# A change to a kernel

A Trainium2 kernel in Tile. Each change is traced through the code before it is run; then its result is given, and at the end why.

## The inputs

From the reference program:

~~~python
D_MODEL = 1024
BATCH = 1
SEQ = 512
DEPTH = 1
CHUNK = 64
Q_BLOCK = 128
MIX_WIDTH = D_MODEL
CONV_CH = MIX_WIDTH // 2
CONV_K = 31
N_HEADS = 8
V_HEAD_DIM = (MIX_WIDTH - CONV_CH) // N_HEADS
QK_NOPE_DIM = 64
QK_ROPE_DIM = 32
QK_HEAD_DIM = QK_NOPE_DIM + QK_ROPE_DIM
Q_LORA_RANK = D_MODEL // 4
KV_LORA_RANK = D_MODEL // 8
ROPE_THETA = 10000.0
IN_WIDTH = 2 * CONV_CH + Q_LORA_RANK + KV_LORA_RANK + QK_ROPE_DIM
N_GROUPS = 4
EXPERTS_PER_GROUP = 8
N_EXPERTS = N_GROUPS * EXPERTS_PER_GROUP
TOP_K = 2
D_EXPERT = D_MODEL // 4
EPS = 1e-6
kernel_name = "hybrid_conv_mla_hmoe_block"
_drawn_inputs = setup_inputs
def setup_inputs(seed: int = 0) -> dict:
    key = jax.random.key(seed)
    ks = jax.random.split(key, 32)
    f32 = jnp.float32
    def nrm(k, shape, scale):
        return jax.random.normal(k, shape, f32) * scale
    def gain(k, n):
        return 1.0 + 0.01 * jax.random.normal(k, (DEPTH, n), f32)
    positions = (jax.random.randint(ks[2], (BATCH, 1), 0, 4096, dtype=jnp.int32)
                 + jnp.arange(SEQ, dtype=jnp.int32)[None, :])
    return {
        "x": nrm(ks[0], (BATCH, SEQ, D_MODEL), 1.0),
        "c": nrm(ks[1], (BATCH, D_MODEL), 1.0),
        "positions": positions,
        "w_ada": nrm(ks[3], (DEPTH, D_MODEL, 6 * D_MODEL), 0.5 * D_MODEL ** -0.5),
        "b_ada": nrm(ks[4], (DEPTH, 6 * D_MODEL), 0.01),
        "norm_mix": gain(ks[5], D_MODEL),
        "w_in": nrm(ks[6], (DEPTH, D_MODEL, IN_WIDTH), D_MODEL ** -0.5),
        "conv_w": nrm(ks[7], (DEPTH, CONV_K, CONV_CH), CONV_K ** -0.5),
        "conv_b": nrm(ks[8], (DEPTH, CONV_CH), 0.01),
        "conv_ln_g": gain(ks[9], CONV_CH),
        "conv_ln_b": nrm(ks[10], (DEPTH, CONV_CH), 0.01),
        "q_a_norm": gain(ks[11], Q_LORA_RANK),
        "w_q_b": nrm(ks[12], (DEPTH, Q_LORA_RANK, N_HEADS * QK_HEAD_DIM), Q_LORA_RANK ** -0.5),
        "kv_a_norm": gain(ks[13], KV_LORA_RANK),
        "w_kv_b": nrm(ks[14], (DEPTH, KV_LORA_RANK, N_HEADS * (QK_NOPE_DIM + V_HEAD_DIM)), KV_LORA_RANK ** -0.5),
        "q_norm": gain(ks[15], QK_HEAD_DIM),
        "k_norm": gain(ks[16], QK_HEAD_DIM),
        "w_out": nrm(ks[17], (DEPTH, MIX_WIDTH, D_MODEL), MIX_WIDTH ** -0.5),
        "norm_ffn": gain(ks[18], D_MODEL),
        "w_group": nrm(ks[19], (DEPTH, D_MODEL, N_GROUPS), D_MODEL ** -0.5),
        "b_group": nrm(ks[20], (DEPTH, N_GROUPS), 0.01),
        "w_expert": nrm(ks[21], (DEPTH, D_MODEL, N_EXPERTS), D_MODEL ** -0.5),
        "b_expert": nrm(ks[22], (DEPTH, N_EXPERTS), 0.01),
        "w_gate_e": nrm(ks[23], (DEPTH, N_EXPERTS, D_MODEL, D_EXPERT), D_MODEL ** -0.5),
        "w_up_e": nrm(ks[24], (DEPTH, N_EXPERTS, D_MODEL, D_EXPERT), D_MODEL ** -0.5),
        "w_down_e": nrm(ks[25], (DEPTH, N_EXPERTS, D_EXPERT, D_MODEL), D_EXPERT ** -0.5),
    }
def setup_inputs(seed=0):
    import zlib
    import numpy as np
    out = dict(_drawn_inputs(seed))
    spreads = {}
    factors = {'b_ada': 5.422,
     'norm_mix': 8.0,
     'conv_b': 8.0,
     'conv_ln_g': 8.0,
     'conv_ln_b': 8.0,
     'q_a_norm': 8.0,
     'kv_a_norm': 8.0,
     'q_norm': 8.0,
     'k_norm': 8.0,
     'norm_ffn': 8.0,
     'b_group': 8.0,
     'b_expert': 8.0}
    for name, (base, spread) in spreads.items():
        noise = np.random.default_rng([zlib.crc32(name.encode()), seed]).standard_normal(out[name].shape)
        drawn = base * np.exp(spread * noise) if base else spread * noise
        out[name] = __import__('jax').numpy.asarray(drawn.astype(out[name].dtype))
    for name, factor in factors.items():
        out[name] = (out[name] * factor).astype(out[name].dtype)
    return out
~~~

## The kernel

This version passes the check below. Parts that the changes do not touch are left out, as marked.

~~~python
import math
from contextlib import ExitStack
from itertools import chain, islice
import numpy as np
import concourse.bass as bass
import concourse.tile as tile
from concourse import mybir
from concourse._compat import with_exitstack
from concourse.masks import make_identity
F32 = mybir.dt.float32
F32R = mybir.dt.float32r
BF16 = mybir.dt.bfloat16
I32 = mybir.dt.int32
AF = mybir.ActivationFunctionType
OP = mybir.AluOpType
# ... lines 16 to 27 left out
EARLY = slice(0, 3), slice(24, 27)
NSTAT, NLONG = 6, 9
NSHORT = 32 - NSTAT - NLONG
CONV_POOL, CONV_PE = (1,), 3
@with_exitstack
def hybrid_block(ctx: ExitStack, tc: tile.TileContext, A, out, dbg=None, stop=None):
# ... lines 34 to 41 left out
            tc.cur_priority = self.p
        def __exit__(self, *a):
            tc.cur_priority = self.old
# ... lines 45 to 51 stand in the diff
    FQ = 0, 1
    F2, F3 = (1, 1, 1, 1), (1, 1, 1, 2)
    WARM = (2, 5, 4, 5, 1, 7)
# ... lines 55 to 58 left out
    REP_AT = 1
    nosync = mybir.DependencyInfo(mybir.DependencyClass.NoSync, mybir.DependencyReason.DATA)
    sync = mybir.DependencyInfo(mybir.DependencyClass.Sync, mybir.DependencyReason.DATA)
# ... lines 62 to 68 stand in the diff
    uid = [0]
    def nm(s):
        uid[0] += 1
# ... lines 72 to 74 left out
    def S(shape, dt=F32):
        return slots.tile(shape, dt, tag="s", name=nm("s"))
    def T(shape=(128, 512), dt=F32):
        return tmp.tile(list(shape), dt, tag="t", name=nm("t"))
    def small(w, dt=F32, bufs=4, tag=None):
        return tmp.tile([128, w], dt, tag=tag or f"sm{w}", name=nm("sm"), bufs=bufs)
    def acc(shape=(128, 512), dt=F32):
        return psum.tile(list(shape), dt, tag="acc", name=nm("acc"), bufs=4)
    def fb(shape=(128, 512), dt=F32):
        return psum.tile(list(shape), dt, tag="f", name=nm("f"), bufs=2)
    def tr(shape=(128, 512), dt=F32):
        return psum.tile(list(shape), dt, tag="tr", name=nm("tr"), bufs=2)
    def C(shape, dt=F32, name=None, uname=None):
        return const.tile(list(shape), dt, tag=name, name=uname or name)
    def mm3(o, lh, ll, rh, rl, start, stop):
        pe.matmul(o, lh, rh, start=start, stop=False)
        pe.matmul(o, lh, rl, start=False, stop=False)
        pe.matmul(o, ll, rh, start=False, stop=stop)
    sm = C([128, _NS], name="smalls")
# ... lines 94 to 101 left out
    def load_x():
        ts = []
        for i in range(2):
            xt = S([128, 2, 1024])
            for s in range(2):
                sp.dma_start(xt[:, s, :], xv[:, 2 * i + s, :])
            ts.append(xt)
# ... lines 109 to 113 left out
    def load_ada(q):
        f, n = ADA[q]
        if n == 1:
            both = S([128, 2, 8, 128])
        for v in (1, 0):
            t = both[:, v] if n == 1 else S([128, 8, 256])
            sp.dma_start(t, w_ada[:, :, v * 1024 + f * 128:v * 1024 + (f + n) * 128])
            ada_a[v, q] = t
    for q, (f, n) in enumerate(ADA):
        load_ada(q)
        if f % 2 == 0:
            win.append(W([128, 2, 672]))
# ... lines 126 to 130 left out
    ident = C([128, 128], name="ident")
    make_identity(nc, ident)
    ones = C([128, 128], name="ones")
    dve.memset(ones, 1.0)
    nhalf = C([128, 8], name="nhalf")
    dve.memset(nhalf, -0.5)
    rsx = C([128, 10], name="rsx")
    ssx = rsx[:, 4:8]
    sel = rsx[:, 8:10]
    G1 = C([128, 8], name="G1")
    H1 = C([128, 8], name="H1")
    dve.tensor_tensor(sel, ident[:, 0:65:64], ident[:, 32:97:64], op=OP.add)
    dve.scalar_tensor_tensor(G1, col("b_sca"), 1.0, col("nm"), op0=OP.add, op1=OP.mult)
    pos = C([128, 4], I32, name="pos")
    pool.dma_start(pos, A["positions"].rearrange("o (t p) -> p (o t)", p=128), allow_slow_non_contiguous=True)
    def mean_eps(ssq, n, scale, eps=EPS):
        t = small(n, tag=f"rs{n}")
# ... lines 148 to 153 left out
    cs = C([128, 8], name="cs")
    act.activation(cs, col("c"), AF.Silu)
    def crep(j):
        return cs[:, j:j + 1].to_broadcast([128, 32])
    xh = [C([128, 2, 1024], name="ud"[i], uname=f"xh{i}") for i in range(2)]
    def x_stats(tt):
        xt = xh[tt // 2][:, tt % 2, :]
        act.activation(xt, xrow(tt), AF.Square, accum_out=ssx[:, tt:tt + 1])
# ... lines 162 to 164 left out
    def ada_mm(q, bank=tr):
        n = 128 * ADA[q][1]
        p = bank()
        for r in range(4):
            for g in range(4):
                j = 2 * r + g % 2
                pe.matmul(p[32 * g:32 * g + 32, :n], crep(j), ada_a[1 - g // 2, q][:, j, :],
                          start=(r == 0), stop=(r == 3), tile_position=(0, 32 * g), skip_group_check=True)
        ada_s[q] = T()
        act.copy(ada_s[q][:, :n], p[:, :n])
    def ada_tr(q, bank=tr):
        p2 = bank()
        for i in range(ADA[q][1]):
            pe.matmul(p2[:, 2 * i:2 * i + 2], ada_s[q][:, 128 * i:128 * (i + 1)], sel, start=True, stop=True, skip_group_check=True)
# ... lines 179 to 182 left out
    hTh = [S([128, 4, 512], F32R) for _ in range(2)]
    hTl = [S([128, 4, 512], F32R) for _ in range(2)]
    whl = {}
    def w_chunk(j):
        q, jj = j // 2, j % 2
        if jj == 0:
            whl[q] = (S([128, 2, 672], F32R), S([128, 2, 672], F32R))
        wh, wl = whl[q]
        act.copy(wh[:, jj], win[q][:, jj])
        dve.tensor_tensor(wl[:, jj], win[q][:, jj], wh[:, jj].bitcast(F32), op=OP.subtract)
    def x_tr(j, pt, tts):
        for tt in tts:
            pe.transpose(pt[:, tt * 128:(tt + 1) * 128], xh[tt // 2][:, tt % 2, j * 128:(j + 1) * 128], ident)
    def h_part(j, pt):
        h = T()
        hh, hl = hTh[j // 4][:, j % 4, :], hTl[j // 4][:, j % 4, :]
        act.activation(hh, pt, AF.Identity, scale=G1[:, j:j + 1], bias=H1[:, j:j + 1])
        dve.tensor_scalar(h, pt, G1[:, j:j + 1], H1[:, j:j + 1], op0=OP.mult, op1=OP.add)
        dve.tensor_tensor(hl, h, hh.bitcast(F32), op=OP.subtract)
    def h_chunk(j):
        w_chunk(j)
        pt = tr()
        x_tr(j, pt, range(4))
        h_part(j, pt)
    def sweep1(j):
# ... lines 208 to 210 left out
        for a in range(2):
            cc = slice(a * 128, (a + 1) * 128)
            mm3(pcv[a], wh[:, jj, cc], wl[:, jj, cc], hh, hl, j == 0, j == 7)
            yield
        for tt in range(4):
            cc = slice(tt * 128, (tt + 1) * 128)
            mm3(pcc[tt][:, :416], hh[:, cc], hl[:, cc], wh[:, jj, 256:], wl[:, jj, 256:], j == 0, j == 7)
            yield
    def run(g, n=100):
        for _ in range(n):
            if next(g, 0) == 0:
                break
    cwh = C([128, 124], name="cwh")
    dve.tensor_scalar(cwh, col("cw"), 0.5, None, op0=OP.mult)
    dw = C([128, 4, 512], name="d", uname="dw")
    rp = S([128, 2048])
    u = S([128, 3, 542])
# ... lines 228 to 245 left out
        act.activation(th, pg, AF.Tanh, scale=0.5)
# ... lines 247 to 252 left out
        (ptaps.append(conv_taps_pool(t)) if t in CONV_POOL else taps.append(conv_taps(t)))
    def load_rep():
        rep.append(C([128, 4, 540], name="u", uname="rep"))
# ... lines 256 to 305 left out
    def rope_tables():
# ... lines 307 to 317 left out
        c1 = 6.28125
# ... lines 319 to 346 left out
    in_order.enter_context(tc.manual_schedule(engines={mybir.EngineType.PE, mybir.EngineType.DVE, mybir.EngineType.Activation}))
    pool_order.enter_context(tc.manual_schedule(engines={mybir.EngineType.Pool}))
# ... lines 349 to 359 left out
    for tt in range(3):
# ... lines 361 to 417 left out
    def load_next():
# ... lines 419 to 423 left out
        elif n < 20:
            part, hf = (n - 15) % 2, (n - 16) // 2
# ... lines 426 to 435 left out
    for tt in range(4):
# ... lines 437 to 442 left out
    for tt in range(4):
# ... lines 444 to 518 left out
    def fill(n=1):
# ... lines 520 to 529 left out
    def c_chunk(c):
        pt = tr()
        for tt in range(4):
# ... lines 533 to 535 left out
        act.activation(t, pt, AF.Copy, scale=g)
# ... lines 537 to 567 left out
    def conv_norm():
        p = fb()
        for t in range(4):
            pe.matmul(p[32 * t:32 * t + 32, :], ones[:, :32], dw[:, t, :], start=True, stop=True,
                      tile_position=(0, 32 * t), skip_group_check=True)
# ... lines 573 to 595 left out
        for tt in range(4):
# ... lines 597 to 626 left out
    def qkv_mm(tt, g):
# ... lines 628 to 669 left out
        act.copy(vt[:, tt, :], pvv)
        return qktok
    def qkv_tr(tt, qktok):
        cc = slice(tt * 128, (tt + 1) * 128)
        for name, tok, dst, g in (("q", qktok[:, 0], qT, "qg"), ("k", qktok[:, 1], kT, "kg")):
            for hh in range(2):
                pt = tr()
                for h in range(4):
                    pe.transpose(pt[:96, h * 128:(h + 1) * 128], tok[:, 4 * hh + h, :], ident)
                i = act.activation(dst[hh][:96, :, cc], pt[:96, :].rearrange("p (h n) -> p h n", h=4), AF.Copy,
                                   scale=col(g)[:96, :])
                mask_rows(dst[hh], (name, hh), i)
                yield i
# ... lines 683 to 688 left out
    for tt in range(4):
# ... lines 690 to 696 left out
        for i, _ in enumerate(qkv_tr(tt, tok)):
# ... lines 698 to 703 left out
    def split_wout(part, hf, hi, lo):
        w = wout[part, hf]
        h, l = who[part, hf] = S([128, 4, 512], F32R), S([128, 4, 512], F32R)
        for k in range(5):
# ... lines 708 to 711 left out
            yield
        load_next()
    po = {}
    def wout_part(tt, hf, ks, start=False, stop=False, cols=slice(0, 512), per=1):
        cc = slice(tt % 2 * 128, tt % 2 * 128 + 128)
        b = tt, hf, cols.start % 512
        if start:
            po[b] = acc()
        for i, (part, k) in enumerate(ks):
            h, l = who[part, hf]
# ... lines 722 to 724 left out
            if (i + 1) % per == 0:
                yield
    KA, KB, KC = [(1, k) for k in range(3)], [(0, k) for k in range(4)], [(1, 3)]
    yT[1] = [S([128, 2, 4, 256], F32R) for _ in range(2)]
    rec = C([128, 8, 4], name="rec")
    last_attn = [None]
    heads = {}
    def scores(h, qt):
        hh, hi = h // 4, h % 4
        if qt == 0:
            heads[h] = dict(rs=small(4, tag="rsum"), mx=small(4, tag="mx"), nb=small(4, tag="nb"), e={})
# ... lines 736 to 741 left out
        e = T()
# ... lines 743 to 745 left out
    def p_tr(h, qt):
        H = heads[h]
        if qt == 0:
            H["pT"] = S([128, 4, 512])
        p = tr()
        for kt in range(qt + 1):
            pe.transpose(p[:, kt * 128:(kt + 1) * 128], H["e"][qt][:, kt * 128:(kt + 1) * 128], ident)
        (dve.tensor_copy if qt in PCOPY else act.copy)(H["pT"][:, :qt + 1, qt * 128:(qt + 1) * 128],
# ... lines 754 to 756 left out
    def attn_out(hp):
        pr = tr()
        for qt in range(4):
            for i in range(2):
                pe.matmul(pr[64 * i:64 * i + 64, qt * 128:(qt + 1) * 128], rec[:, 2 * hp + i, qt:qt + 1].to_broadcast([128, 64]), ident,
                          start=True, stop=True, tile_position=(0, 64 * i), skip_group_check=True)
        rb = T()
        act.copy(rb, pr)
        o = acc()
        for kt in range(4):
            for i in range(2):
                h = 2 * hp + i
                last_attn[0] = pe.matmul(o[64 * i:64 * i + 64, kt * 128:], vt[:, kt, 64 * h:64 * h + 64],
                                         heads[h]["pT"][:, kt, kt * 128:], start=(kt == 0), stop=(kt == 3),
                                         tile_position=(0, 64 * i), skip_group_check=True)
        def finish():
            y = T()
# ... lines 774 to 778 left out
    assert [ORDER.count(k) for k in "els"] == [NSTAT // 2, NLONG // 2, NSHORT // 4]
    LAG = 2
    HI, LO, HI1, LO1 = dve.tensor_copy, pool, act.copy, dve
# ... lines 782 to 821 left out
    wd = A["w_down_e"][0].rearrange("e (p c) d -> e p c d", c=2)
    UE, ULONG, NQ = NSTAT // 2, NLONG // 2, NSHORT // 4
# ... lines 824 to 830 stand in the diff
    def load(key, n):
        e, part = key
        o = Wtile()
        o.room = room.pop(0)
        shape = [128, 2, 1024] if part == "d" else [128, 2, 4, 256]
        o.t = (W if o.room == "r" else S)(shape)
        if isinstance(e, int):
            pick = lambda w: w[e]
        else:
            if part == 0:
                reg_of[e] = sp.value_load(od[0:1, e[1]:e[1] + 1], min_val=0, max_val=31)
# ... lines 842 to 860 left out
    for kind in ORDER:
        n_ = sum(k[0] == kind for k in units)
        if kind == "e":
            u_ = n_, [r_.start + n_ for r_ in EARLY], 2
        elif kind == "l":
            u_ = UE + n_, [("p", P0 + 1 + 2 * n_ + i) for i in range(2)], 2
        elif kind == "s":
            u_ = UX + 1 + n_, [("p", Q0 + 1 + 4 * n_ + i) for i in range(4)], 4
        else:
            u_ = UX, [("p", P0), ("p", Q0)], "x"
        ks = [[(e, part) for e in u_[1]] for part in (0, 1, "d")]
        keys += sum(ks if units else [ks[0], ks[2], ks[1]], [])
        units.append((kind, *u_))
# ... lines 874 to 876 left out
    def loads_upto(n):
        while room and nxt[0] < min(n, len(keys)):
            m = LAST.get(keys[nxt[0]], 1)
            if len(room) < m:
                break
            load_keys(keys[nxt[0]:nxt[0] + m])
# ... lines 883 to 889 stand in the diff
            return C([128] + list(shape), dt, name=nm("r"))
# ... lines 891 to 897 stand in the diff
    pool.dma_start(wr[:, :, 0:4], A["w_group"][0].rearrange("(j p) n -> p j n", p=128))
    pool.dma_start(wr[:, :, 8:40], A["w_expert"][0].rearrange("(j p) n -> p j n", p=128))
# ... lines 900 to 902 left out
    gw = C([128, 2, 1024], name="d", uname="gw")
    ga, gf = gw[:, 0], gw[:, 1]
    for i in range(2):
        for hf in range(2):
            sp.dma_start(gw[:, i, 512 * hf:512 * hf + 512], rows[i][2 * i + hf:2 * i + hf + 1, :].to_broadcast([128, 512]))
    run(split_wout(0, 1, HI1, LO1))
    loads_upto(5)
    prb = tr()
    for j in range(8):
        pe.matmul(prb[:, :40], H2n[:, j:j + 1].to_broadcast([128, 128]), wr[:, j, :], start=(j == 0), stop=(j == 7))
    rbias = C([128, 40], name="rbias")
    dve.tensor_tensor(rbias, prb[:, :40], col("rb"), op=OP.add)
    wrg = wr
    dve.tensor_tensor(wrg, wr, G2n[:, :, None].to_broadcast([128, 8, 40]), op=OP.mult)
    def iota(o, pattern, base, cm=0):
        pool.iota(o, pattern=pattern, base=base, channel_multiplier=cm, allow_small_or_imprecise_dtypes=True)
# ... lines 919 to 931 stand in the diff
    dve.tensor_scalar(tokm, tokid, 1000.0, None, op0=OP.subtract)
    kbase, krow, junk, perm, enum = (R([32])[:32] for _ in range(5))
# ... lines 934 to 947 stand in the diff
    onesb = C([128, 128], BF16, name="onesb")
    dve.memset(onesb, 1.0)
    Mall = C([128, 4, 2, 32], BF16, name="Mall")
    val = R([16])
# ... lines 952 to 954 left out
    ridx = C([128, 8], I32, name="ridx")
    ss2 = R([4, 3])
    dve.memset(ss2, 0.0)
    rs2 = R([4])
    scat = []
    roots = []
    PARTS = {tt: [(0, 512), (512, 1024)] if tt < 3 else [(0, 512), (512, 768), (768, 1024)] for tt in range(4)}
    def x2_part(tt, i):
        xr = xrow(tt)
        c0, c1 = PARTS[tt][i]
        hs, ps = slice(c0, c1), slice(c0 % 512, (c1 - 1) % 512 + 1)
        m = T()[:, :c1 - c0]
        dve.tensor_tensor(m, po[tt, c0 // 512, ps.start][:, ps], ga[:, hs], op=OP.mult)
        dve.tensor_tensor(xr[:, hs], xr[:, hs], m, op=OP.add)
        jk = T()[:, :c1 - c0]
        act.activation(jk, xr[:, hs], AF.Square, accum_out=ss2[:, tt, i:i + 1])
        if c1 == 1024:
            st = small(1, tag="st", bufs=2)
            dve.tensor_reduce(st, ss2[:, tt, :], axis=AX.X, op=OP.add)
            roots.append(rstd(rs2[:, tt:tt + 1], st, 1, 1.0 / 1024))
    routed = {}
    plt = []
    def route(tt):
        xr = xrow(tt)
        xc = xr.rearrange("p (q j) -> p j q", j=8)
        if not plt:
            plt.append(fb([128, 4, 40]))
        pl = plt[0][:, tt, :]
        for c0, c1 in PARTS[tt]:
            js = range(c0 // 128, c1 // 128)
            pt = tr()
            for i, j in enumerate(js):
                pe.transpose(pt[:, i * 128:(i + 1) * 128], xr[:, j * 128:(j + 1) * 128], ident)
            xT = T()
            act.copy(xT[:, :c1 - c0], pt[:, :c1 - c0])
            yield
            for i, j in enumerate(js):
                pe.matmul(pl, xT[:, i * 128:(i + 1) * 128], wrg[:, j, :], start=(tt == 0 and j == 0), stop=(j == 7), skip_group_check=True)
            yield
        for hf in range(2):
            xp = T((128, 512))
            act.activation(xp.rearrange("p (j q) -> p j q", j=4), xc[:, 4 * hf:4 * hf + 4, :], AF.Copy, scale=rs2[:, tt:tt + 1])
            act.dma_start(xg[tt * 128:(tt + 1) * 128, 512 * hf:512 * hf + 512], xp)
        L = small(40, tag="L", bufs=4)
        dve.scalar_tensor_tensor(L, pl, rs2[:, tt:tt + 1], rbias, op0=OP.mult, op1=OP.add)
        m8 = small(8, tag="m8", bufs=8)
        i8 = small(8, mybir.dt.uint32, tag="i8", bufs=8)
        dve.max(m8, L[:, :8])
        dve.max_index(i8, m8, L[:, :8])
        pen = small(4, tag="pen", bufs=2)
        dve.tensor_tensor(pen, i4, i8[:, 0:1].to_broadcast([128, 4]), op=OP.not_equal)
        elm = small(32, tag="elm", bufs=2)
        dve.scalar_tensor_tensor(elm.rearrange("p (g e) -> p g e", e=8), pen[:, :, None].to_broadcast([128, 4, 8]), -1e30,
                                 L[:, 8:40].rearrange("p (g e) -> p g e", e=8), op0=OP.mult, op1=OP.add)
        e8 = small(8, tag="m8", bufs=8)
        j8 = small(8, mybir.dt.uint32, tag="i8", bufs=8)
        dve.max(e8, elm)
        dve.max_index(j8, e8, elm)
        M = Mall[:, tt]
        dve.tensor_tensor(M, i32[:, None, :].to_broadcast([128, 2, 32]), j8[:, 0:2, None].to_broadcast([128, 2, 32]), op=OP.is_equal)
        yield
        pk = tr()
# ... lines 1017 to 1019 left out
        if tt == 3:
            cnt.append(tr())
            for t in range(8):
                pe.matmul(cnt[0][:32, :32], onesb[:, :32], Mall[:, t // 2, t % 2, :], start=(t == 0), stop=(t == 7))
        mr = small(2, tag="mr", bufs=2)
        first_two = slice(EARLY[0].start, EARLY[1].start + 1, EARLY[1].start - EARLY[0].start)
        dve.tensor_tensor(mr, M[:, 0, first_two], M[:, 1, first_two], op=OP.add)
        dve.tensor_scalar(mr, mr, rs2[:, tt:tt + 1], None, op0=OP.mult)
        rh = R([2, 32])
        dve.tensor_scalar(rh, M, tokm[:, tt:tt + 1], None, op0=OP.mult)
        oh0[tt] = R([128]) if tt < 2 else small(128, tag="oh0", bufs=2)
        o = oh0[tt].rearrange("p (e q) -> p e q", e=2)
        i64b = i64[:, None, :].to_broadcast([128, 2, 64])
        dve.tensor_tensor(o, i64b, pk[:, first_two, None].to_broadcast([128, 2, 64]), op=OP.is_equal)
        dve.tensor_tensor(o, o, mr[:, :, None].to_broadcast([128, 2, 64]), op=OP.mult)
        rk = small(2, tag="rk", bufs=4)
# ... lines 1036 to 1043 stand in the diff
    def order_keys():
        dve.scalar_tensor_tensor(krow, cnt[0][:32, :32], 32.0, kbase, op0=OP.mult, op1=OP.add)
        dve.scalar_tensor_tensor(junk, krow, 1.0, ident[:32, :32], op0=OP.mult, op1=OP.mult, accum_out=kcol)
        dve.scalar_tensor_tensor(junk, krow, kcol, ones[:32, :32], op0=OP.is_gt, op1=OP.mult, accum_out=place_of)
        dve.tensor_scalar(enum, e32, place_of, ecol, op0=OP.is_equal, op1=OP.mult)
# ... lines 1049 to 1055 stand in the diff
        if not pg:
            pg.extend([acc(), acc()])
        for hf in range(2):
            pe.matmul(pg[hf], oh0[tt], xrow(tt)[:, 512 * hf:512 * hf + 512], start=(tt == 0), stop=(tt == 3), skip_group_check=True)
            yield
    pst = []
    def place(tt, o, r):
        if not pst:
            pst.append(fb())
# ... lines 1065 to 1090 stand in the diff
        for tt in range(4):
            L, m8, e8, j8, M, rh, rk, hot = routed[tt]
            dve.tensor_scalar(ng[:, tt, 0:1], m8[:, 0:1], -1.0, None, op0=OP.mult)
            dve.tensor_scalar(ng[:, tt, 1:2], e8[:, 0:1], -1.0, None, op0=OP.mult)
        for tt in range(4):
            L, m8, e8, j8, M, rh, rk, hot = routed[tt]
            jk3 = small(4, tag="jk3", bufs=2)
            act.activation(jk3, L[:, :4], AF.Exp, bias=ng[:, tt, 0:1], accum_out=gs[:, tt, 0:1])
            act.activation(gs[:, tt, 1:2], e8[:, 1:2], AF.Exp, bias=ng[:, tt, 1:2])
        den = R([4])
        dve.scalar_tensor_tensor(den, gs[:, :, 1], 1.0, gs[:, :, 0], op0=OP.add, op1=OP.mult)
        dve.reciprocal(valv[:, :, 0, 1], den)
        dve.tensor_tensor(valv[:, :, 1, 1], valv[:, :, 0, 1], gs[:, :, 1], op=OP.mult)
        ov = R([4, 2])
# ... lines 1105 to 1129 stand in the diff
                                            in_=valv[:, tt, k, :], in_offset=None, bounds_check=NROW - 1, oob_is_err=False)
                for o in scat:
                    tc.declare_no_dep(d.ins, o.ins, reason="rows of other tokens")
                scat.append(d)
    def steps(main, n, side, m):
# ... lines 1135 to 1140 stand in the diff
        todo.append((n, len(todo), f))
    for tt in range(4):
        step = lambda k=1, tt=tt: run(rs_[tt], k)
        places = lambda tt=tt: (place(tt, 0, routed[tt][5]), tt < 3 and by_expert(tt, 0, routed[tt][5]))
        n = 5 * tt + (5 if tt < 3 else 8)
        for d, f in ((0, lambda tt=tt: x2_part(tt, 0)), (D0, step), (D1, step)):
            at(n + d, f)
        if tt < 3:
            n = 31 + 8 * tt
# ... lines 1150 to 1160 stand in the diff
                 *[wout_part(tt, 1, KA + KC + KB, True, True) for tt in range(3)],
                 *[wout_part(3, 1, ks, ks[0][0] == 1, ks[0][0] == 0, slice(256 * i, 256 * i + 256), 2)
                   for ks in (KA + KC, KB) for i in range(2)])
# ... lines 1164 to 1173 left out
    sidx = C([128, 16], I32, name="sidx")
    first_rows = dve.tensor_scalar(sidx[:, :UE], pst[0][:, :UE], 1000.0, None, op0=OP.add)
    dve.tensor_scalar(sv[:, :UE, 0], pst[0][:, :UE], 1000.0, None, op0=OP.add)
# ... lines 1177 to 1187 stand in the diff
        dve.tensor_scalar(xn[:32, 4:5], place_of, Q0 - 0.5, 32.0, op0=OP.is_gt, op1=OP.mult)
        dve.tensor_scalar(xn[:32, 5:6], place_of, float(P0), -32.0, op0=OP.is_equal, op1=OP.mult)
        dve.tensor_tensor(xn[:32, 4:5], xn[:32, 4:5], xn[:32, 5:6], op=OP.add)
        dve.tensor_tensor(xn[:32, 0:1], nkey, xn[:32, 4:5], op=OP.add)
        dve.tensor_scalar(xe[:32], thr[:32], xn[:32, 0:1], None, op0=OP.is_lt)
        dve.tensor_reduce(xn[:32, 1:2], xe[:32], axis=AX.X, op=OP.add)
        xb = C([128, 2], BF16, name="xb")
        dve.tensor_copy(xb[:32], xn[:32, 1:2].to_broadcast([32, 2]))
        yield
        pcn2 = acc()
        pe.matmul(pcn2[:32, :2], ltri[:32, :32], xb[:32], start=True, stop=True)
        yield
        i24 = tokrow[:, :NOVER]
        dve.tensor_copy(xn[:32, 2:3], pcn2[:32, 0:1])
        dve.tensor_tensor(xn[:32, 3:4], xn[:32, 1:2], xn[:32, 2:3], op=OP.add)
        tab = R([2 * NOVER + 8])
        dve.memset(tab[:32], 0.0)
        dve.tensor_copy(tab[:32, 2 * NOVER:2 * NOVER + 1], xn[:32, 1:2])
        ta, tb = R([NOVER]), R([NOVER])
        dve.tensor_scalar(ta[:32], i24[:32], xn[:32, 2:3], None, op0=OP.is_ge)
        dve.scalar_tensor_tensor(ta[:32], i24[:32], xn[:32, 3:4], ta[:32], op0=OP.is_lt, op1=OP.mult)
        dve.tensor_scalar(tab[:32, 0:NOVER], ta[:32], ecol, None, op0=OP.mult)
        dve.tensor_scalar(tb[:32], i24[:32], xn[:32, 2:3], 64.0, op0=OP.subtract, op1=OP.mult)
        dve.tensor_scalar(xn[:32, 5:6], ecol, 512.0, 32.0 + 64.0 - NROW, op0=OP.mult, op1=OP.add)
        dve.tensor_tensor(xn[:32, 5:6], xn[:32, 5:6], xn[:32, 4:5], op=OP.subtract)
        dve.tensor_scalar(tb[:32], tb[:32], xn[:32, 5:6], None, op0=OP.add)
        dve.tensor_tensor(tab[:32, NOVER:2 * NOVER], tb[:32], ta[:32], op=OP.mult)
        yield
# ... lines 1216 to 1225 stand in the diff
    class Unit:
        def __init__(self, kind, tokf, gate, buf, weights, first=False):
# ... lines 1228 to 1236 stand in the diff
                for j in range(4):
                    pe.transpose(pt[:, j * n:(j + 1) * n], chunks[:n, 4 * hf + j, :], ident[:n, :n])
# ... lines 1239 to 1253 stand in the diff
            for j in range(8):
                if j == 4 and between:
                    between()
                for o_, w_, i in self.pieces:
                    w = self.weights(i, j // 4)
                    sl = slice(o_, o_ + w_)
                    pe.matmul(gu[sl, :], self.hg[:, j, sl], w.t[:, :, j % 4, :],
                              start=(j == 0), stop=(j == 7), tile_position=(0, o_), skip_group_check=True)
            sl = T()
            act.activation(sl[:n, :256], gu[:n, :256], AF.Silu)
            self.a = sl[:n, 256:].rearrange("p (c q) -> p c q", c=2)
            dve.tensor_tensor(self.a, sl[:n, :256].rearrange("p (q c) -> p c q", c=2), gu[:n, 256:].rearrange("p (q c) -> p c q", c=2),
                              op=OP.mult)
        def turn(self):
            n = self.n
            pt = tr()
            for c in range(2):
                pe.transpose(pt[:, n * c:n * c + n], self.a[:, c, :], ident[:n, :n])
            self.aT = T()
            act.copy(self.aT[:, :2 * n], pt[:, :2 * n])
        def down(self, eng=pool):
            n = self.n
            self.yhl = S([128, 2, 1024], F32R)
            for hf in range(2):
                hs = slice(512 * hf, 512 * hf + 512)
                o = acc()
                for c in range(2):
                    for o_, w_, i in self.pieces:
                        w = self.weights(i, "d")
                        pe.matmul(o[o_:o_ + w_, :], self.aT[:, n * c + o_:n * c + o_ + w_], w.t[:, c, hs],
                                  start=(c == 0), stop=(c == 1), tile_position=(0, o_), skip_group_check=True)
                yf = T()
                dve.scalar_tensor_tensor(yf[:n], o[:n], self.gate, gf[:n, hs], op0=OP.mult, op1=OP.mult)
# ... lines 1287 to 1299 stand in the diff
                    sp.dma_start(out[0, tt * 128:(tt + 1) * 128, 512 * hf:512 * hf + 512], xr)
                yield
    def table_rows(o, reg, n):
# ... lines 1303 to 1312 stand in the diff
            return
        _, pr_, es, kind = units[n_]
        buf = gb[:, n_ % 2, :]
        if n_:
            gather(sidx[:, pr_:pr_ + 1], buf, 128)
        rows_of[n_] = (kind, sv[:, pr_, 0:1], sv[:, pr_, 1:2], buf, lambda i, part: Wt[es[i], part],
                       n_ == 0)
    def start(n_):
# ... lines 1321 to 1326 stand in the diff
    fetch(0)
    fetch(1)
    loads_upto(len(keys))
    cur = start(0)
# ... lines 1331 to 1377 stand in the diff
        room += r_
        loads_upto(len(keys))
        prev, cur = cur, nxt_u
# ... lines 1381 to 1386 stand in the diff
            o = Wtile()
            o.t = W([128, 2, 1024] if part == "d" else [128, 2, 4, 256])
# ... lines 1389 to 1396 left out
        ot_ = small(2, tag="ovt", bufs=2)
        oix = small(1, I32, tag="ovi", bufs=2)
        table_rows(ot_[:64], pool.value_load(oi[0:1, NOVER + k:NOVER + k + 1], min_val=0, max_val=NROW - 64), 64)
        dve.tensor_copy(oix[:64], ot_[:64, 0:1])
        buf = gb[:, 0, :]
        gather(oix[:64], buf[:64], 64)
        u_ = Unit(1, ot_[:64, 0:1], ot_[:64, 1:2], buf, lambda i, part: Wo[part])
        u_.complete()
# ... lines 1405 to 1411 stand in the diff
            over_body(k)
            if k < NOVER - 1:
# ... lines 1414 to 1418 left out
def pack(inputs):
# ... lines 1420 to 1424 left out
    nat = lambda v: np.ascontiguousarray(v.reshape(-1, 128).T)
# ... lines 1426 to 1466 left out
    a.update(pack(inputs))
    return a
# ... lines 1469 to 1475 stand in the diff
        args[name] = nc.dram_tensor(f"in_{name}_dram", a.shape, mybir.dt.from_np(a.dtype), kind="ExternalInput").ap()
    out = nc.dram_tensor("out_0_dram", (1, 512, 1024), F32, kind="ExternalOutput").ap()
# ... lines 1478 to 1481 left out
~~~

## The check

Each version is built for the chip and then run in the instruction-level simulator with its race detector on. The run must end, and the outputs must be finite and agree with the reference within bounds. A version can fail by a data race, a semaphore race, a deadlock, NaN or inf, wrong values, a read of memory that it has not written, or a refusal by the build. The simulator fills memory that was never written with NaN and refuses most reads of bytes that still belong to an earlier tile. Tile gives a tile its slot at its first write; tiles of one tag take their slots in the order in which the code first writes them, while other ready work may be reordered; a deadlock over slots is found when the kernel is built.

## Change 1, to the kernel above

~~~diff
--- before.py
+++ after.py
@@ -45,7 +45,7 @@
     def dump(name, ap):
         if name in dbg:
             nc.gpsimd.dma_start(dbg[name], ap)
-    NW, NSL = 4, 17
+    NW, NSL = 4, 18
     RD = 0, 1
     TK, TQ = 1, 2
     PT = 0
@@ -62,7 +62,7 @@
     const = ctx.enter_context(tc.tile_pool(name="const", bufs=1))
     ring = ctx.enter_context(tc.tile_pool(name="ring", bufs=NW))
     slots = ctx.enter_context(tc.tile_pool(name="slots", bufs=NSL))
-    tmp = ctx.enter_context(tc.tile_pool(name="tmp", bufs=6))
+    tmp = ctx.enter_context(tc.tile_pool(name="tmp", bufs=7))
     psum = ctx.enter_context(tc.tile_pool(name="psum", bufs=1, space=PS))
     dram = ctx.enter_context(tc.tile_pool(name="dram", bufs=1, space=bass.MemoryType.DRAM))
     ctx.enter_context(tc.manual_schedule(engines={mybir.EngineType.SP}))
@@ -824,7 +824,7 @@
     UX = UE + ULONG
     UO = UX + 1 + NQ
     P0, Q0 = NSTAT, NSTAT + NLONG
-    room = ["r"] * 4 + ["s"] * 14
+    room = ["r"] * 4 + ["s"] * 15
     Wt, reg_of = {}, {}
     class Wtile:
         pass
@@ -883,7 +883,7 @@
             nxt[0] += m
     dve.scalar_tensor_tensor(G2, G2, 1.0, col("nf"), op0=OP.add, op1=OP.mult)
     dve.scalar_tensor_tensor(G2n, G2n, 1.0, col("nfn"), op0=OP.add, op1=OP.mult)
-    rt = C([128, 2160], name="u", uname="rt")
+    rt = C([128, 2416], name="u", uname="rt")
     rpos = [0]
     def R(shape, dt=F32):
         if dt != F32:
@@ -891,7 +891,7 @@
         n = int(np.prod(shape))
         o = rt[:, rpos[0]:rpos[0] + n]
         rpos[0] += (n + 7) // 8 * 8
-        assert rpos[0] <= 2160
+        assert rpos[0] <= 2416
         return o if len(shape) == 1 else o.rearrange("p (a b) -> p a b", b=shape[1])
     wr = R([8, 40])
     pool.memset(wr, 0.0)
@@ -919,13 +919,9 @@
     NROW = 32 * 512
     table = dram.tile([NROW, 2], F32, tag="table", name="table")
     xg = dram.tile([512, 1024], F32, tag="xg", name="xg")
-    tfill = T([128, NROW // 128, 2])
-    dve.memset(tfill[:, :, 0], 1000.0)
-    dve.memset(tfill[:, :, 1], 0.0)
-    fill = pool.dma_start(table.rearrange("(p a) b -> p a b", p=128), tfill)
     tokrow = R([512])
     iota(tokrow, [[1, 512]], 0)
-    i4, i32, i64 = tokrow[:, :4], tokrow[:, :32], tokrow[:, :64]
+    i4, i32, i64, i96 = (tokrow[:, :n] for n in (4, 32, 64, 96))
     tokid = R([4])
     iota(tokid, [[128, 4]], 0, 1)
     tokm = R([4])
@@ -934,14 +930,13 @@
     cols4 = R([8])
     kcol, place_of, ecol, nkey = (cols4[:32, i:i + 1] for i in range(4))
     sv = R([16, 2])
-    Vt = rt[:32, :128]
+    Vt = rt[:32, :192]
     i32, e32 = tokrow[:, :32], tokrow[:32, :32]
     iota(ecol, [[0, 1]], 0, 1)
     dve.tensor_scalar(kbase, e32, -1.0, 31.0, op0=OP.mult, op1=OP.add)
     for r_ in EARLY:
         dve.tensor_scalar(kbase[:, r_], e32[:, r_], -20000.0, 1e6, op0=OP.mult, op1=OP.add)
     od = C([32, 32], I32, name="od")
-    ox = C([32, 1], I32, name="ox")
     ltri = C([128, 128], BF16, name="ltri")
     pool.memset(ltri, 1.0)
     pool.affine_select(ltri, ltri, pattern=[[1, 128]], compare_op=OP.is_gt, fill=0.0, base=0, channel_multiplier=-1)
@@ -1036,8 +1031,8 @@
         for k in range(2):
             jk2 = small(32, tag="jk2", bufs=2)
             dve.scalar_tensor_tensor(jk2, M[:, k], 1.0, pk[:, :32], op0=OP.mult, op1=OP.mult, accum_out=rk[:, k:k + 1])
-        hot = R([2, 64])
-        dve.tensor_tensor(hot, i64b, rk[:, :, None].to_broadcast([128, 2, 64]), op=OP.is_equal)
+        hot = R([2, 96])
+        dve.tensor_tensor(hot, i96[:, None, :].to_broadcast([128, 2, 96]), rk[:, :, None].to_broadcast([128, 2, 96]), op=OP.is_equal)
         routed[tt] = L, m8, e8, j8, M, rh, rk, hot
         yield
     pg, oh0, cnt = [], {}, []
@@ -1049,7 +1044,6 @@
     def order_out():
         pe.matmul(cnt[0][:32, 128:160], ones[:32, :32], enum, start=False, stop=True, skip_group_check=True)
         dve.tensor_copy(od, cnt[0][:32, 128:160])
-        dve.tensor_scalar(ox, cnt[0][:32, 128 + P0:129 + P0], 512.0, 32.0, op0=OP.mult, op1=OP.add)
         dve.tensor_scalar(perm, e32, place_of, None, op0=OP.is_equal)
         dve.scalar_tensor_tensor(junk, cnt[0][:32, :32], 1.0, ident[:32, :32], op0=OP.mult, op1=OP.mult, accum_out=nkey)
     def first_unit(tt):
@@ -1065,26 +1059,25 @@
         hot = routed[tt][-1]
         for k in range(2):
             for h in range(2):
-                pe.matmul(pst[0][64 * h:64 * h + 64, o:o + UE], hot[:, k, :], r[:, k, EARLY[h]],
+                pe.matmul(pst[0][64 * h:64 * h + 64, o:o + UE], hot[:, k, :64], r[:, k, EARLY[h]],
                           start=(tt == 0 and k == 0 and o == 0), stop=(tt == 3 and k == 1), tile_position=(0, 64 * h),
                           skip_group_check=True)
     def by_expert(tt, o, r):
         hot = routed[tt][-1]
         for k in range(2):
-            pe.matmul(pst[0][:32, 128 + o:192 + o], r[:, k, :], hot[:, k, :], start=False, stop=(tt == 3 and k == 1),
+            pe.matmul(pst[0][:32, 128 + o:224 + o], r[:, k, :], hot[:, k, :], start=False, stop=(tt == 3 and k == 1),
                       tile_position=(0, 0), skip_group_check=True)
     def by_unit(o):
-        v = Vt[:, o:o + 64]
-        c = 256 + o
+        v = Vt[:, 96 * o:96 * o + 96]
+        c = 320 + 16 * o
+        def to(r0, n, c0, c1, v_, p):
+            pe.matmul(pst[0][r0:r0 + n, c + c0:c + c1], v_, p, start=False, stop=True, tile_position=(0, r0), skip_group_check=True)
         for h in range(2):
-            pe.matmul(pst[0][64 * h:64 * h + 64, c:c + ULONG], v, perm[:, P0 + 1 + h:Q0:2],
-                      start=False, stop=True, tile_position=(0, 64 * h), skip_group_check=True)
-        pe.matmul(pst[0][:64, c + ULONG:c + ULONG + 1], v, perm[:, P0:P0 + 1],
-                  start=False, stop=True, tile_position=(0, 0), skip_group_check=True)
+            to(64 * h, 64, 0, ULONG, v[:, :64], perm[:, P0 + 1 + h:Q0:2])
+        to(0, 64, ULONG, ULONG + 1, v[:, :64], perm[:, P0:P0 + 1])
+        to(64, 32, ULONG, ULONG + 1, v[:, 64:], perm[:, P0:P0 + 1])
         for i in range(4):
-            x_ = i < 2
-            pe.matmul(pst[0][32 * i:32 * i + 32, c + ULONG + x_:c + UO - UE], v[:, :32], perm[:, Q0 + 1 + i - 4 * (not x_)::4],
-                      start=False, stop=True, tile_position=(0, 32 * i), skip_group_check=True)
+            to(32 * i, 32, ULONG + (i < 3), UO - UE, v[:, :32], perm[:, Q0 + (i + 1) % 4::4] if i < 3 else perm[:, Q0::4])
     def gates():
         gs = R([4, 2])
         ng = R([4, 2])
@@ -1105,25 +1098,31 @@
         for tt in range(4):
             L, m8, e8, j8, M, rh, rk, hot = routed[tt]
             dve.tensor_tensor(rh, M, valv[:, tt, :, 1:2].to_broadcast([128, 2, 32]), op=OP.mult)
+        yield
+        for tt in range(4):
+            place(tt, 64, routed[tt][5])
+            by_expert(tt, 96, routed[tt][5])
+        dve.tensor_copy(sv[:, :UE, 1], pst[0][:, 64:64 + UE])
+        dve.tensor_copy(Vt[:, 96:], pst[0][:32, 224:320])
+        yield
+        by_unit(1)
+        dve.tensor_copy(sv[:, UE:UO, 1], pst[0][:, 336:336 + UO - UE])
+        for tt in range(4):
+            L, m8, e8, j8, M, rh, rk, hot = routed[tt]
             rx = ov[:, tt, :]
             dve.scalar_tensor_tensor(rx, j8[:, 0:2], 512.0, rk, op0=OP.mult, op1=OP.add)
             dve.tensor_scalar(rk, rk, 31.5, 1e6, op0=OP.is_lt, op1=OP.mult)
             dve.scalar_tensor_tensor(ridx[:, 2 * tt:2 * tt + 2], rx, 32.0, rk, op0=OP.subtract, op1=OP.add)
         yield
-        for tt in range(4):
-            place(tt, 64, routed[tt][5])
-            by_expert(tt, 64, routed[tt][5])
-        dve.tensor_copy(sv[:, :UE, 1], pst[0][:, 64:64 + UE])
-        dve.tensor_copy(Vt[:, 64:], pst[0][:32, 192:256])
-        yield
-        by_unit(64)
-        dve.tensor_copy(sv[:, UE:UO, 1], pst[0][:, 320:320 + UO - UE])
-        yield
     def rows_by_unit():
         by_unit(0)
-        dve.tensor_scalar(sidx[:, UE:UO], pst[0][:, 256:256 + UO - UE], 1000.0, None, op0=OP.add)
-        dve.tensor_scalar(sv[:, UE:UO, 0], pst[0][:, 256:256 + UO - UE], 1000.0, None, op0=OP.add)
+        dve.tensor_scalar(sidx[:, UE:UO], pst[0][:, 320:320 + UO - UE], 1000.0, None, op0=OP.add)
+        dve.tensor_scalar(sv[:, UE:UO, 0], pst[0][:, 320:320 + UO - UE], 1000.0, None, op0=OP.add)
     def scatter():
+        tfill = T([128, NROW // 128, 2])
+        dve.memset(tfill[:, :, 0], 1000.0)
+        dve.memset(tfill[:, :, 1], 0.0)
+        pool.dma_start(table.rearrange("(p a) b -> p a b", p=128), tfill)
         for tt in range(4):
             for k in range(2):
                 d = pool.indirect_dma_start(out=table, out_offset=bass.IndirectOffsetOnAxis(ap=ridx[:, 2 * tt + k:2 * tt + k + 1], axis=0),
@@ -1135,6 +1134,8 @@
         for _ in range(m):
             run(main, n)
             run(side, 1)
+    gb = S([128, 2, 1024])
+    pool.memset(gb, 0.0)
     rs_ = [route(tt) for tt in range(4)]
     todo = []
     def at(n, f):
@@ -1150,11 +1151,14 @@
             for d, f in ((0, lambda tt=tt: x2_part(tt, 1)), (D0, step), (D1, lambda step=step: step(2)), (D2 if tt < 2 else 8.5, step),
                          (D3 if tt < 2 else 11.5, places)):
                 at(n + d, f)
+    def first_rows_out():
+        act.copy(gb[:, 0, :512], pg[0])
+        dve.tensor_copy(gb[:, 0, 512:], pg[1])
     rows0 = chain(*[first_unit(tt) for tt in range(3)])
     last_rows = first_unit(3)
     for n, f in ((53, lambda: x2_part(3, 1)), (53, lambda: run(rows0, 2)), (55, lambda: x2_part(3, 2)), (55.1, step),
                  (55.6, lambda: run(rows0, 1)), (55.8, step), (56, step), (56.1, lambda: run(rows0, 1)), (57, lambda: step(2)),
-                 (58, lambda: run(rows0, 2)), (60, step), (61, lambda: run(last_rows)), (62, places)):
+                 (58, lambda: run(rows0, 2)), (60, step), (61, lambda: (run(last_rows), first_rows_out())), (62, places)):
         at(n, f)
     todo.sort()
     main = chain(*[wout_part(tt, 0, (KB if tt < 3 else KA + KB) + KC, tt == 3, True) for tt in range(4)],
@@ -1177,11 +1181,11 @@
     order_keys()
     order_out()
     by_expert(3, 0, routed[3][5])
-    dve.tensor_copy(Vt[:, :64], pst[0][:32, 128:192])
+    dve.tensor_copy(Vt[:, :96], pst[0][:32, 128:224])
     NOVER = 24
     oi = C([128, 2 * NOVER + 8], I32, name="oi")
     def over_table():
-        rpos[0] = 128
+        rpos[0] = 192
         thr = R([8])
         iota(thr, [[64, 8]], 64)
         xe, xn = R([8]), R([6])
@@ -1216,10 +1220,8 @@
         pov = acc()
         pe.matmul(pov[:, :2 * NOVER + 8], ones[:32, :], tab[:32, :], start=True, stop=True)
         yield
-        ov = R([2 * NOVER + 1])
-        dve.tensor_copy(ov, pov[:, :2 * NOVER + 1])
-        dve.tensor_scalar(ov[:, NOVER:2 * NOVER], ov[:, NOVER:2 * NOVER], NROW - 64.0, None, op0=OP.add)
-        dve.tensor_copy(oi[:, :2 * NOVER + 1], ov)
+        dve.tensor_copy(oi[:, :2 * NOVER + 1], pov[:, :2 * NOVER + 1])
+        dve.tensor_scalar(oi[:, NOVER:2 * NOVER], pov[:, NOVER:2 * NOVER], NROW - 64.0, None, op0=OP.add)
     def gather(idx, buf, n):
         return pool.indirect_dma_start(out=buf, out_offset=None, in_=xg,
                                        in_offset=bass.IndirectOffsetOnAxis(ap=idx, axis=0), bounds_check=511, oob_is_err=False)
@@ -1228,9 +1230,6 @@
             self.pieces, self.gate, self.buf, self.weights = PIECES[kind], gate, buf, weights
             n = self.n = sum(self.pieces[-1][:2])
             self.hg = hg
-            if first:
-                act.copy(buf[:, :512], pg[0])
-                dve.tensor_copy(buf[:, 512:], pg[1])
             chunks = buf.rearrange("p (q j) -> p j q", j=8) if first else buf.rearrange("p (j q) -> p j q", j=8)
             for hf in range(2):
                 pt = tr()
@@ -1239,15 +1238,16 @@
                 if hf == 0:
                     for j in range(4):
                         act.activation(self.hg[:, j, :n], pt[:, j * n:(j + 1) * n], AF.Identity, scale=G2[:, j:j + 1], bias=H2[:, j:j + 1])
-            self.rest = pt, tokf
+            self.pt, self.tokf = pt, tokf
+        def one_hot(self):
+            self.ot = T((128, 512), F32R)
+            dve.tensor_scalar(self.ot[:self.n], tokrow[:self.n], self.tokf, None, op0=OP.is_equal)
         def complete(self):
-            pt, tokf = self.rest
+            pt = self.pt
             n = self.n
             h4 = self.hg[:, 4:, :n]
             dve.tensor_tensor(h4, pt[:, :4 * n].rearrange("p (j q) -> p j q", j=4), G2[:, 4:, None].to_broadcast([128, 4, n]), op=OP.mult)
             dve.tensor_tensor(h4, h4, H2[:, 4:, None].to_broadcast([128, 4, n]), op=OP.add)
-            self.ot = T((128, 512), F32R)
-            dve.tensor_scalar(self.ot[:n], tokrow[:n], tokf, None, op0=OP.is_equal)
         def gate_up(self, between=None):
             n = self.n
             gu = acc()
@@ -1287,13 +1287,16 @@
                 act.copy(self.yhl[:n, 0, hs], yf[:n])
                 eng.tensor_tensor(self.yhl[:n, 1, hs], yf[:n], self.yhl[:n, 0, hs].bitcast(F32), op=OP.subtract)
                 yield
-    def combine(u_, banks=None, store=False):
+    def combine(us, banks=None, store=False):
+        for u_ in us:
+            u_.one_hot()
         for hf in range(2):
             for tt in range(4):
                 o = banks[tt]() if banks else fb()
-                for k in range(2):
-                    pe.matmul(o, u_.ot[:u_.n, tt * 128:(tt + 1) * 128], u_.yhl[:u_.n, k, 512 * hf:512 * hf + 512],
-                              start=(k == 0), stop=(k == 1))
+                for m, u_ in enumerate(us):
+                    for k in range(2):
+                        pe.matmul(o, u_.ot[:u_.n, tt * 128:(tt + 1) * 128], u_.yhl[:u_.n, k, 512 * hf:512 * hf + 512],
+                                  start=(m == 0 and k == 0), stop=(m == len(us) - 1 and k == 1))
                 xr = xrow(tt)[:, 512 * hf:512 * hf + 512]
                 dve.tensor_tensor(xr, xr, o, op=OP.add)
                 if store:
@@ -1303,10 +1306,7 @@
         d = pool.dma_start(o, table[bass.ds(reg, n)])
         for o in scat:
             tc.add_manual_dep(d.ins, o.ins.name, sync, reason="table")
-    gb = S([128, 2, 1024])
     hg = ga.rearrange("p (j q) -> p j q", j=8)
-    clear = pool.memset(gb, 0.0)
-    tc.add_manual_dep(clear.ins, roots[-1].ins.name, nosync, reason="off the routing's way")
     rows_of = {}
     def fetch(n_):
         if n_ >= len(units):
@@ -1321,6 +1321,8 @@
         if n_ >= len(units):
             return None
         u_ = Unit(*rows_of[n_])
+        if n_ == 1:
+            rows_by_unit()
         fetch(n_ + 2)
         return u_
     pool_order.enter_context(tc.manual_schedule(engines={mybir.EngineType.Pool}))
@@ -1331,47 +1333,37 @@
     cur.complete()
     gate = gates()
     run(gate, 1)
-    comb, side, prev = iter(()), over_table(), None
-    xrows = small(2, tag="xrows", bufs=1)
+    comb, done, side, prev = iter(()), [], over_table(), None
     for n_ in range(len(units)):
         last = n_ == len(units) - 1
         if last:
             run(comb)
             run(prev.down())
-            comb = combine(prev)
-        cur.gate_up(lambda: (run(comb, 8 if last else 2), n_ or rows_by_unit()))
-        if n_ == 0:
-            run(gate, 1)
-            scatter()
-        run(comb, 2)
+            comb = combine([prev])
+        cur.gate_up(lambda: last and run(comb))
+        if n_ == 1:
+            run(gate)
         nxt_u = start(n_ + 1)
-        run(comb)
         if nxt_u:
             nxt_u.complete()
-        if n_ == 0:
-            run(gate)
         if last:
             cur.turn()
-            down, comb = cur.down(dve), combine(cur, (fb, fb, tr, tr), True)
+            down, comb = cur.down(dve), combine([cur], (fb, fb, tr, tr), True)
             for hf in range(2):
                 run(down, 1)
                 run(comb, 4)
             break
         if prev:
             run(prev.down())
-            comb = combine(prev)
+            done.append(prev)
+        cur.turn()
+        if len(done) == 2:
+            comb, done = combine(done), []
+        run(comb, 4)
+        if n_ > 1:
             run(side, 1)
-        cur.turn()
-        run(comb, 2)
-        if prev:
-            run(side, 1)
-        if n_ == 3:
-            table_rows(xrows[64:96], pool.value_load(ox[0:1, 0:1], min_val=0, max_val=NROW - 512 + 32), 32)
-        if n_ == 5:
-            dve.tensor_copy(sidx[64:96, UX:UX + 1], xrows[64:96, 0:1])
-            dve.tensor_copy(sv[64:96, UX, :], xrows[64:96])
         r_ = [Wt[e, part].room for part in (0, 1) for e in units[n_][2]]
-        if n_ < 2:
+        if n_ < 3:
             r_.remove("s")
         if n_:
             r_ += [Wt[e, "d"].room for e in units[n_ - 1][2]]
@@ -1381,6 +1373,8 @@
     pool_order.close()
     in_order.close()
     def over_body(k):
+        if k == 0:
+            scatter()
         reg = sp.value_load(oi[0:1, k:k + 1], min_val=0, max_val=31)
         Wo = {}
         for part in (0, 1, "d"):
@@ -1405,7 +1399,7 @@
         u_.gate_up()
         u_.turn()
         run(u_.down())
-        run(combine(u_))
+        run(combine([u_]))
     n_over = nc.values_load(oi[0:1, 2 * NOVER:2 * NOVER + 1], min_val=0, max_val=NOVER)
     def nest(k):
         with tc.If(n_over > k):
@@ -1469,7 +1463,7 @@
 def kernel(**inputs):
     import concourse.bacc as bacc
     from concourse.bass_utils import run_bass_kernel_spmd
-    nc = bacc.Bacc("TRN2", target_bir_lowering=False, num_devices=1)
+    nc = bacc.Bacc("TRN2", target_bir_lowering=False, num_devices=1, dynamic_dma_scratch_size=4096)
     arrays, args = {}, {}
     for name, a in arrays_of(inputs).items():
         arrays[f"in_{name}_dram"] = a
~~~

### Trace

1. The diff in order.
 - `NSL` 17 to 18, `tmp` bufs 6 to 7, `room` "s" 14 to 15.
 - `rt` 2160 to 2416 columns; `hot` [2,64] to [2,96]; `Vt` 128 to 192 columns.
 - Table fill moves into `scatter`; `ox` and `xrows` go.
 - `by_expert` writes pst columns 128+o to 224+o; `by_unit` writes at 320 and 336.
 - `gates` is reordered.
 - `gb` is allocated and cleared before the routes; `first_rows_out` copies `pg` at 61.
 - `over_table` restarts at 192 and drops `ov`.
 - `one_hot` is split from `complete`; `combine` takes a list.
 - The unit loop pairs combines; `scatter` runs in `over_body(0)`; DMA scratch becomes 4096.

2. Space. An "s" slot is 8 KiB (2·1024·4), a "t" slot 2 KiB, `rt` grows 256·4 = 1 KiB: 8192+2048+1024 = 11264 bytes. The Trainium skill's SBUF page gives 16 KiB per partition for descriptor scratch; at 4096 bytes it returns 12288. `ox` and `xrows` also go, so the net falls by at least 1024 bytes.

3. Is 4 KiB enough for descriptors? The DMA page gives 16 B descriptors and rings over 16 partitions per side: 16·4096/16 = 4096 per side, 256 per engine. The printed `w_expert` load has 128·8 = 1024 runs, about 64 per engine plus one. A gather has 128 rows, the fill 128 runs. These fit; left-out Pool DMAs cannot be counted.

4. Does `rt` hold? Four `hot` tiles grow by 64 columns each, 256 in all, the same as the bound. Printed offsets: `wr` 0..320, `tokrow` 320..832, `tokid` 832, `tokm` 840, five [32] tiles 848..1008, `cols4` 1008, `sv` 1016..1048, `val` from 1048. Left-out lines could only push later tiles higher.

5. `over_table` restarts at 192: thr 200, xe 208, xn 216, tab (56) 272, ta 296, tb 320. It stops exactly where `tokrow` starts; dropping the 56-column `ov` makes that true. `Vt` is 0..192, so the two do not meet. Is `val`, now read late by `scatter`, overwritten? It sits above 1048 and `ridx` is its own const tile, so both survive. `wr` is last read by the routes.

6. Do the R() calls in `gates` come after the reset? `gs`, `ng`, `den` and `ov` are all taken before the first yield, in `run(gate, 1)` before the loop. `over_table` first runs at n_=2, and `run(gate)` ends at n_=1. The order holds.

7. PSUM `pst`. `place` with tt=0, k=0, o=0 starts on partitions 0-63 and 64-127, clearing bits in all quadrants. Later columns: 64..66 by place, 128..223 and 224..319 by `by_expert`, 320..328 and 336..344 by `by_unit`. They are disjoint and end below 512. On the PSUM page, a write without the start flag overwrites where the bit is clear, and bits go per quadrant × column. Column c+4 gets rows 0-63 from `to(0,64,...)`, 64-95 from `to(64,32,...)`, 96-127 from i=3: one write per quadrant.

8. Shapes in `by_unit`. NSTAT=6, NLONG=9 give UE=3, ULONG=4, UX=7, NQ=17//4=4, UO=12, P0=6, Q0=15. h=0 takes perm 7,9,11,13 into four columns; h=1 takes 8,10,12,14. i=0,1,2 take 16.., 17.., 18.. step 4, four values into c+5..c+9. i=3 takes 15,19,23,27,31, five values into c+4..c+9. Unit s0 holds 16,17,18,19, which agrees; UX holds P0 and Q0. P0's ranks 64..95 come from `v[:, 64:]`, and `hot` now spans 96. This replaces the `ox` table read, with the overflow formula (P0 served 96) unchanged.

9. Readers of `sidx` and `sv`. fetch(2) at start(0) reads column 2, written by `first_rows`. fetch(3) comes at start(2), n_=1; `rows_by_unit` ran in start(1), n_=0, before it. Gates in `sv[..,1]` are first read by u0.down at n_=1, after that trip's `run(gate)`. `rh` is overwritten only after `by_expert(3, 0, ...)`, and `place(tt, 64, ...)` reads the new values.

10. `gb`. The Pool memset comes first in code, then `first_rows_out` after `run(last_rows)`, whose matmul has stop at tt=3. The rows0 runs total 2+1+1+2 = 6 = 3·2. Unit 0 reads `gb[:,0]`; fetch(2) overwrites it after the transposes are issued, a write-after-read that Tile tracks. Skipped out-of-range rows keep finite data.

11. Could early `gb` deadlock over slots? Live then: 2 x tiles, up to 8 `who`, 4 `yT`, one "s" weight from the first 5 keys, `gb`: 16 of 18. In the loop 15 rooms + `gb` + 2 x = 18. Trips 0, 1, 2 each remove one "s", leaving 12 rooms and 3 slots for `yhl`.

12. Pairing by hand. n_=1: u0.down. n_=2: u1.down, combine [u0,u1], four steps. n_=3: u2.down with u0,u1 live, three `yhl`; the remaining four steps then free two. n_=4: u3.down, next pair. n_=10: u9.down, pair [u8,u9], four steps. n_=11: `run(comb)`, then u10 alone, then u11. All twelve are combined once, never above three `yhl`. Is "s" present for each remove? Unit 0's part-1 tiles are after the four "r" keys, so yes; units 1 and 2 use "s". Rooms in circulation are 18, 17, 16 against 17, 16, 16 before, so no weight is missing earlier.

13. "t" tiles: two `ot`, cur's `sl`, prev's `aT`, two `yf` make 6 of 7. "f" banks: `pst` is last read at n_=1 and `combine` starts at n_=2. The start flag falls only on m=0, k=0 and stop on the last, so the pair adds in one group.

14. `scatter` inside the If: fill, then eight indirect writes, tracked through `table`. k=0 is the outermost nest, so it precedes every `table_rows`, which adds sync edges from `scat`. With no overflow the table is never read. `oi` is copied from `pov`, then columns 24..47 rewritten with the offset; 49 columns are defined, and VectorE may read PSUM.

15. Other names: `i96` is defined; `i64b` still has `i64`. A left-out use of the old `fill` cannot be seen.

16. Weighing. No step reached a fault. The riskiest new access is `scatter`'s late read of `valv` after `over_table` reuses `rt`; `rpos[0] = 192` with the removed `ov` ends at 320, below it. Remaining doubt lies in the smaller scratch and the cross-block dependencies. The forecast is that it passes.

Verdict before the run: it passes the check (chance of passing: 82 in 100).

### Result

The version passed the check. It also gave the right result on a Trainium2 chip.

## Why change 1 passed

A near version read memory that it had not written, or went out of bounds:

~~~text
RuntimeError: Attempt to read data for sbuf tensor sidx_2771 (id: 391) accessed memory that's uninitialized
~~~

From that version to this one:

~~~diff
--- before.py
+++ after.py
@@ -1221,8 +1221,6 @@
         pe.matmul(pov[:, :2 * NOVER + 8], ones[:32, :], tab[:32, :], start=True, stop=True)
         yield
-        ov = R([2 * NOVER + 1])
-        dve.tensor_copy(ov, pov[:, :2 * NOVER + 1])
-        dve.tensor_scalar(ov[:, NOVER:2 * NOVER], ov[:, NOVER:2 * NOVER], NROW - 64.0, None, op0=OP.add)
-        dve.tensor_copy(oi[:, :2 * NOVER + 1], ov)
+        dve.tensor_copy(oi[:, :2 * NOVER + 1], pov[:, :2 * NOVER + 1])
+        dve.tensor_scalar(oi[:, NOVER:2 * NOVER], pov[:, NOVER:2 * NOVER], NROW - 64.0, None, op0=OP.add)
     def gather(idx, buf, n):
         return pool.indirect_dma_start(out=buf, out_offset=None, in_=xg,
@@ -1324,4 +1322,6 @@
             return None
         u_ = Unit(*rows_of[n_])
+        if n_ == 1:
+            rows_by_unit()
         fetch(n_ + 2)
         return u_
@@ -1347,6 +1347,4 @@
         if nxt_u:
             nxt_u.complete()
-        if n_ == 0:
-            rows_by_unit()
         if last:
             cur.turn()
~~~

The place most likely to break is the first use of the later units' row indices. `start(n_)` ends with `fetch(n_ + 2)`, so `start(1)`, called in trip 0, issues `fetch(3)`. That runs `gather(sidx[:, pr_:pr_ + 1], buf, 128)`. Before the loop only `sidx[:, :UE]` is written, by `first_rows`, and `UE` is 3. Columns `UE:UO`, 3 to 11, are written only by `rows_by_unit`.

In this version `if n_ == 1: rows_by_unit()` stands inside `start`, after the `Unit` and before `fetch(n_ + 2)`, so the indices are written before the gather reads them. `start(0)` issues only `fetch(2)`, which `first_rows` can serve if the third unit is an early one; `ORDER` is not printed.

The near version called `rows_by_unit()` under `if n_ == 0` after `start(n_ + 1)` and `nxt_u.complete()`, hence after `fetch(3)`. Its message, uninitialized data in `sidx_2771`, fits exactly that gather; the column is not named, so column 3 or above is likely. Tile orders a reader after writers that precede it in the code and cannot supply a later write. The deciding rule, written before first read in program order, comes from the code and the message. The chip result confirms this version; the near version on a chip is not run.

The trace in hindsight. The forecast was right. Step 9 came nearest, but on a false count: "fetch(3) comes at start(2), n_=1". By `fetch(n_ + 2)`, `fetch(3)` comes in `start(1)`, in trip 0, the same call that runs `rows_by_unit`. The trace thereby credited a whole trip of margin where only the order of two adjacent lines inside `start` protects the read, and step 16 named `scatter`'s read of `valv` as the riskiest access instead.

Step 3 left the Pool DMAs that are not printed uncounted, and step 15 left uses of the old `fill` open. The build and chip result settle that neither stops this kernel. Overflow execution in step 14 stays open, since the result does not show that the `If` was taken.

To carry over. When index production is moved in a loop that prefetches ahead, compute which call issues each fetch from its offset and check that the index columns are written earlier in the code than that fetch.
